# A change to a kernel

A Trainium2 kernel in raw Bass. Each change is traced through the code before it is run; then its result is given, and at the end why.

## The inputs

From the reference program:

~~~python
D_MODEL = 1024
BATCH = 1
SEQ = 256
DEPTH = 1
HEAD_DIM = 64
SWA_Q_HEADS = 8
SWA_KV_HEADS = 2
SWA_GROUP = SWA_Q_HEADS // SWA_KV_HEADS
WINDOW = 128
FOX_HEADS = 4
MLA_HEADS = 4
MLA_Q_RANK = 256
MLA_KV_RANK = 128
MLA_NOPE_DIM = 64
MLA_ROPE_DIM = 32
MLA_V_DIM = 64
ROPE_THETA = 10000.0
REL_BUCKETS = 32
REL_MAX_DIST = 128
D_FF = 2816
CONV_WIDTH = 3
Q_BLOCK = 128
EPS = 1e-6
NEG_INF = -1e30
SWA_WIDTH = SWA_Q_HEADS * HEAD_DIM
FOX_WIDTH = FOX_HEADS * HEAD_DIM
MLA_WIDTH = MLA_HEADS * MLA_V_DIM
MIX_WIDTH = SWA_WIDTH + FOX_WIDTH + MLA_WIDTH
SWA_COLS = (SWA_Q_HEADS + 2 * SWA_KV_HEADS) * HEAD_DIM
FOX_COLS = 3 * FOX_HEADS * HEAD_DIM + FOX_HEADS
MLA_COLS = MLA_Q_RANK + MLA_KV_RANK + MLA_ROPE_DIM
IN_COLS = SWA_COLS + FOX_COLS + MLA_COLS
MLA_QK_DIM = MLA_NOPE_DIM + MLA_ROPE_DIM
DEPTH_2 = 2
N_SB_HEADS = 8
N_MOBA_HEADS = 8
N_ATT_HEADS = N_SB_HEADS + N_MOBA_HEADS
ATT_W = N_ATT_HEADS * HEAD_DIM
SB_QBLOCK = 128
MOBA_BLOCK = 256
MOBA_TOPK = 3
NEG = -1e30
def setup_inputs(seed=0):
    out = dict(first_inputs(seed))
    for name, value in second_inputs(seed + 1).items():
        if name != "x":
            out[name + "_2"] = value
    return out
def setup_inputs(seed=0):
    import zlib
    import numpy as np
    out = dict(_drawn_inputs(seed))
    spreads = {}
    factors = {'swa_sinks': 3.27, 'conv_b': 2.961, 'ret_gn_2': 4.108}
    for name, (base, spread) in spreads.items():
        noise = np.random.default_rng([zlib.crc32(name.encode()), seed]).standard_normal(out[name].shape)
        drawn = base * np.exp(spread * noise) if base else spread * noise
        out[name] = __import__('jax').numpy.asarray(drawn.astype(out[name].dtype))
    for name, factor in factors.items():
        out[name] = (out[name] * factor).astype(out[name].dtype)
    return out
~~~

## The kernel

This version passes the check below. Parts that the changes do not touch are left out, as marked.

~~~python
import math
from contextlib import ExitStack
import concourse.bass as bass
import numpy as np
from concourse import mybir
F32 = mybir.dt.float32
F32R = mybir.dt.float32r
ACT = mybir.ActivationFunctionType
ALU = mybir.AluOpType
P = 128
S = 256
D = 1024
# ... lines 13 to 86 left out
    for at, steps_, f in ADA_STEPS:
# ... lines 88 to 125 left out
PRE, LATENT, GROUP, GROUP_F, POST, FFNPRE, FFNPOST, L0, L0F, L1, L1F, FINAL = range(12)
AHEAD = {FFNPRE: "up", L0: "qkv", L0F: "gu0", L1: "ret_in", L1F: "gu1"}
SPLIT_AHEAD = {norm: PH[name].chunk0 + 1 for norm, name in AHEAD.items()}
SPLITS = [LATENT, FFNPRE, L0, L0F, L1, L1F]
def nth(norm):
    return sum(bool(NORM_GROUPS[i]) for i in range(norm + 1))
# ... lines 132 to 137 left out
def groups_before(norm):
    return sum(len(NORM_GROUPS[i]) for i in range(norm))
def gathered_before(norm):
    return sum(additions(i, n) for i in range(norm) for n in NORM_GROUPS[i])
DEFERRED = (FFNPRE, L0, L0F, L1, L1F)
DEFERRED_CHUNKS = 3
ROW_STAGE = {FFNPRE: 0, L0: 1}
ZW = S + 2
def deferred_before(norm):
# ... lines 147 to 153 stand in the diff
    for g, n in enumerate(NORM_GROUPS[norm]):
        if k < at + n:
            return g
        at += n
FINAL_SPLIT = 6
HEADS1, HEADS2 = 16, 8
# ... lines 160 to 167 left out
def build(nc, dram):
    ctx = ExitStack()
    with ctx:
        def sb(name, n, dt=F32, parts=P):
            return ctx.enter_context(nc.sbuf_tensor(name, [parts, n], dt))
        def sem(name):
            return ctx.enter_context(nc.semaphore(name))
        raw = [sb(f"raw{i}", CHUNK) for i in range(RAW_SLOTS)]
        w_hi = [sb(f"w_hi{i}", CHUNK, F32R) for i in range(SPLIT_SLOTS)]
        w_lo = [sb(f"w_lo{i}", CHUNK, F32R) for i in range(SPLIT_SLOTS)]
        h_hi, h_lo = sb("h_hi", DT * ZW, F32R), sb("h_lo", DT * ZW, F32R)
        hid_hi, hid_lo = sb("hid_hi", FT * S, F32R), sb("hid_lo", FT * S, F32R)
        x = sb("x", DT * S)
        cols = sb("cols", NCOLS)
        ident, ones = sb("ident", P), sb("ones", S)
# ... lines 183 to 192 stand in the diff
        cond_silu = arena[:, ADA0 - D:ADA0]
        ada_raw = [arena[:, ADA0 + i * CHUNK:ADA0 + (i + 1) * CHUNK] for i in range(2)]
        def parts(table, end=ADA0 - D):
            at, out = 0, {}
            for name, n in table:
                out[name] = arena[:, at:at + n]
# ... lines 199 to 204 left out
        a2["rot"] = diag[:, 0:2 * S]
        rt["rot"] = rt["t"][:, 0:2 * S]
        x_rows, row_h = e0["sq"], e0["y"]
        def row_part(of, r, n):
            return of[:, r * D + n * 512:r * D + (n + 1) * 512]
        def turned_x(k):
            return (tra + att + sco[1:])[k % 5][:, 0:S]
# ... lines 212 to 220 left out
        psum = [ctx.enter_context(nc.psum_tensor(f"psum{i}", [P, 512], F32)) for i in range(8)]
        lin, sco, tra, att = psum[0:2], psum[2:4], psum[4:6], psum[6:8]
        ssum = sco[0][:, 0:6]
        turned, side = tra, att[1]
        def sums_bank(i):
            return {LATENT: side, FFNPRE: att[0], L0: att[0]}.get(i, sco[0])[:, 0:6]
        def spread_bank(i, g):
            return {LATENT: side, FFNPRE: att[1], L0: att[1]}.get(i, sco[1])[:, g * S:(g + 1) * S]
        x_in, x_rows_in = sem("x_in"), [sem(f"x_rows_in{i}") for i in range(2)]
        cols_in, tab1_in, tab2_in, tab3_in = (sem(n) for n in ("cols_in", "tab1_in", "tab2_in", "tab3_in"))
        onehot_in, ident_in, band_out, bias_in, y_out = sem("onehot_in"), sem("ident_in"), sem("band_out"), sem("bias_in"), sem("y_out")
        raw_in = [sem(f"raw_in{i}") for i in range(RAW_SLOTS)]
        hi_ready, split_ready, half_done = sem("hi_ready"), sem("split_ready"), sem("half_done")
        row_done = sem("row_done")
        lin_free = [sem(f"lin_free{i}") for i in range(2)]
        mla_units, v_rows, gate_turned = sem("mla_units"), sem("v_rows"), sem("gate_turned")
        rows_done, row_sq, row_copied, row_ms, row_root, row_diag, row_turned, row_x = (sem(n) for n in (
            "rows_done", "row_sq", "row_copied", "row_ms", "row_root", "row_diag", "row_turned", "row_x"))
        settled_conv, settled_qk = sem("settled_conv"), sem("settled_qk")
        mix_sq, mix_sum, mix_ms, mix_root, mix_fac, mix_hh, mix_tiles = (sem(n) for n in (
            "mix_sq", "mix_sum", "mix_ms", "mix_root", "mix_fac", "mix_hh", "mix_tiles"))
        mix_part, mla_scaled, swa_left, row_y = (sem(n) for n in ("mix_part", "mla_scaled", "swa_left", "row_y"))
        ada_in = [sem(f"ada_in{i}") for i in range(2)]
        ada_sum, ada_out, cond_in, cond_ready = (sem(n) for n in ("ada_sum", "ada_out", "cond_in", "cond_ready"))
        ones_filled, band_ps, band_ready = sem("ones_filled"), sem("band_ps"), sem("band_ready")
        sq_ready, ssum_ready = sem("sq_ready"), sem("ssum_ready")
        pre_sq, pre_ms, pre_root, pre_factor, pre_turned, pre_hh, pre_tiles = (sem(n) for n in (
# ... lines 248 to 254 stand in the diff
        rbc_copied, first_left, settled, first_products = (sem(n) for n in ("rbc_copied", "first_left", "settled", "first_products"))
        sq_added, busy_ready = sem("sq_added"), sem("busy_ready")
        x_gains, pool_tiles, rbc_twin = sem("x_gains"), sem("pool_tiles"), sem("rbc_twin")
        dve_chain, act_chain = sem("dve_chain"), sem("act_chain")
        rot_ready, rot_done, f_in, f_ln, f_ready = (sem(n) for n in (
            "rot_ready", "rot_done", "f_in", "f_ln", "f_ready"))
        scores, scores_read, exps, probs, trans, trans_out, pv, att_out, o_hi, o_tiles = (sem(n) for n in (
            "scores", "scores_read", "exps", "probs", "trans", "trans_out", "pv", "att_out", "o_hi", "o_tiles"))
        z_ready, z_masked, z_neg, z_exp, z_ln, lm_ready, z_sum, z_sticks, stick = (sem(n) for n in (
# ... lines 264 to 272 stand in the diff
                n = (unit + 1 - b) // 2
                if n > 0:
                    eng.wait_ge(lin_free[b], n)
        def unit_free(eng, ph, step, f):
            if ph.unit0 + f(step.j) >= 2:
                eng.wait_ge(lin_free[(ph.unit0 + f(step.j)) % 2], step.n(lambda c: (ph.unit0 + f(c)) // 2))
        def leave(ins, unit):
# ... lines 280 to 282 left out
        def over(ap, n):
            return ap.unsqueeze(1).to_broadcast([ap.shape[0], n, ap.shape[1]])
# ... lines 285 to 288 left out
        NORM = {
# ... lines 290 to 293 left out
        for i, layer, which in ((L0, 0, 0), (L0F, 0, 3), (L1, 1, 0), (L1F, 1, 3)):
            NORM[i] = (x[:, :], e0["sq"], e0["y"],
                       lambda k, i=i: gscale[:, 8 * (L0, L0F, L1, L1F).index(i) + k:8 * (L0, L0F, L1, L1F).index(i) + k + 1],
                       lambda k, layer=layer, which=which: mod_col(layer, which, k), hh, hl)
        RET_IN_AT = FT - DT
        NORM[L1] = NORM[L1][:5] + (hid_hi[:, RET_IN_AT * S:], hid_lo[:, RET_IN_AT * S:])
        Z_IN = {FFNPRE: (hid_hi, hid_lo), L0: (hid_hi, hid_lo), L0F: (hid_hi, hid_lo), L1: (h_hi, h_lo), L1F: (hid_hi, hid_lo)}
        Z_PARTS = {FFNPRE: ((0, DT, FT * S - DT * ZW),), L0: ((0, DT, 0),),
                   L0F: ((0, DT, FT * S - DT * ZW),), L1: ((0, DT, 0),), L1F: ((0, 5, 2 * DT * S), (5, DT, 4 * S))}
# ... lines 303 to 379 left out
        ret_rbc_of = lambda h: sco[1][:, h % 2 * S:h % 2 * S + S]
        def of_head(ap, n):
            return ap[:, n * 384:(n + 1) * 384]
        stick_bank = lambda n: (sco + tra)[n % 4][:, 0:384]
        def start_bank(ph, c, b):
            first = (sco, tra) if ph.name in ("up", "qkv") else (tra, att)
            return first[c][b] if c < 2 else lin[(ph.unit0 + 3 + b) % 2]
        SPARE = {"up": {5: att[0], 6: att[1]}, "gu0": {5: sco[0], 6: sco[1]}, "gu1": {5: sco[0], 6: sco[1]}}
# ... lines 388 to 402 left out
        def mix_cut(p):
            at = (MIX_AT + PAIR_TILE[p]) * S
            return slice(at, at + S)
        def ring(p):
            return slice(p % RING * S, (p % RING + 1) * S)
        def out_ready(eng, c, first, r, n):
            if (r, n) == (1, 1):
                eng.wait_ge(half_done, 2 * (PH["w_out"].chunk0 + c + 1))
            else:
                eng.wait_ge(mix_part, (1 if first == OUT_MLA else 4 if first == OUT_SWA else 7) + 2 * r + n)
# ... lines 413 to 419 stand in the diff
        @block.sync
        def _(sp):
            for r in range(2):
                cut = slice(r * D, (r + 1) * D)
                sp.dma_start(x_rows[:, cut], dram["x_rows"][:, cut]).then_inc(x_rows_in[r], 16)
            sp.dma_start(ident[:, :], dram["ident"]).then_inc(ident_in, 16)
# ... lines 426 to 444 left out
            def phase(ph):
                load = weights_of(ph)
                def one(step):
# ... lines 448 to 458 left out
                    if ph.name == "gu1" and step.j == 9:
                        sp.wait_ge(h_tiles, tiles_before(FINAL))
                        sp.wait_ge(ada_out, ada_before("gu1", 0))
# ... lines 462 to 483 left out
        def _(pool):
            added = [0]
            def add_squares(i):
                sq, k0 = NORM[i][1], 0
                for n in NORM_GROUPS[i]:
                    acc = sq[:, k0 * S:(k0 + 1) * S]
                    for k in range(k0 + 1, k0 + 1 + additions(i, n)):
# ... lines 491 to 493 left out
                        nc.gpsimd.tensor_tensor(acc, acc, sq[:, k * S:(k + 1) * S], ALU.add).then_inc(sq_added, 1)
                        added[0] += 1
                    k0 += n
            def hidden(step):
# ... lines 498 to 504 left out
                nc.gpsimd.tensor_tensor(hid_lo[:, cut], hid, hid_hi[:, cut].bitcast(F32), ALU.subtract).then_inc(hid_tiles, 1)
            def remainder(base):
                def one(step):
# ... lines 508 to 510 left out
                    nc.gpsimd.tensor_tensor(hid_lo[:, cut], ff["hid"][:, S * (j % 2):S * (j % 2) + S], hid_hi[:, cut].bitcast(F32),
                                            ALU.subtract).then_inc(hid_tiles, 1)
# ... lines 513 to 530 left out
            for i in range(len(NORM_GROUPS)):
# ... lines 532 to 537 left out
                if i == L1:
                    for h in range(RET_H):
                        pool.wait_ge(ret_sq, 2 * h + 2)
                        nc.gpsimd.tensor_tensor(rt["sq"][:, 0:512], rt["sq"][:, 0:512], rt["sq"][:, 512:1024], ALU.add)\
                            .then_inc(ret_added, 1)
                        pool.wait_ge(ret_added, 2 * h + 1)
                        nc.gpsimd.tensor_tensor(rt["sq"][:, 0:S], rt["sq"][:, 0:S], rt["sq"][:, S:2 * S], ALU.add).then_inc(ret_added, 1)
# ... lines 545 to 553 left out
        def _(act):
            chain = [0]
            def link(ins):
                chain[0] += 1
                ins.then_inc(act_chain, 1)
                act.wait_ge(act_chain, chain[0])
            def hi(chunk, step=None, ph=None, ahead=None):
                if chunk >= CHUNKS or chunk in SPLIT_AHEAD.values() and ahead is None:
                    return
                of, c = phase_of(chunk)
# ... lines 564 to 574 left out
            def square(i, k=0, n=1, src=None):
                to, at = NORM[i][1], slice(k * S, (k + n) * S)
                nc.scalar.activation(to[:, at], NORM[i][0][:, at] if src is None else src, ACT.Square).then_inc(sq_ready, n)
            def warm_root(i):
                nc.scalar.activation(warm[:, i:i + 1], ones[:, 0:1], ACT.Sqrt)
            def root(i):
                n = 2 * len(NORM_GROUPS[i])
                act.wait_ge(ms_ready, nth(i))
                nc.scalar.activation(stat[:, 6:6 + n], stat[:, 0:n], ACT.Sqrt).then_inc(root_ready, 1)
            def round_tile(i, k):
                _, _, tmp, _, shift, dst, _ = NORM[i]
                cut = slice(k * S, (k + 1) * S)
                act.wait_ge(t_ready, scaled_before(i) + k + 1)
# ... lines 588 to 597 left out
            nc.scalar.activation(busy[:, :], ones[:, :], ACT.Copy).then_inc(busy_ready, 1)
            for r in range(2):
                act.wait_ge(x_rows_in[r], 16)
                nc.scalar.activation(row_part(row_h, r, 0), row_part(x_rows, r, 0), ACT.Square, scale=D ** -0.5,
                                     accum_out=row_stat[:, 28 + r:29 + r]).then_inc(pre_sq, 1)
# ... lines 603 to 609 left out
            nc.scalar.activation(row_stat[:, 6:8], row_stat[:, 0:2], ACT.Sqrt).then_inc(pre_root, 1)
            act.wait_ge(pre_factor, 1)
            nc.scalar.activation(row_part(row_h, 0, 0), row_part(x_rows, 0, 0), ACT.Identity, scale=row_stat[:, 24:25]).then_inc(pre_first_row, 1)
# ... lines 613 to 693 left out
            def leave_rows(r):
                to = a1["gate"][:, S + r * P:S + r * P + P].rearrange("p (a b) -> p a b", a=4)
# ... lines 696 to 732 left out
            nc.scalar.activation(a, a, ACT.Ln, bias=ones[:, 0:1]).then_inc(f_ln, 1)
# ... lines 734 to 763 left out
            def round_shift(i, part=0):
                act.wait_ge(gain_ready, (L0, L0F, L1, L1F).index(i) + 1)
                nc.scalar.activation(z_shift(i, 0, part), shifts(i, part), ACT.Copy).then_inc(z_shift_hi, 1)
            def mix_squares(ph):
                for r in range(2):
                    for n in range(2):
# ... lines 770 to 775 left out
                        nc.scalar.activation(e0["sq"][:, (2 * r + n) * 512:(2 * r + n + 1) * 512], mix_row(r, n), ACT.Square,
                                             scale=D ** -0.5, accum_out=row_stat[:, at:at + 1]).then_inc(row_sq, 1)
                act.wait_ge(row_ms, 1)
                nc.scalar.activation(row_stat[:, 6:8], row_stat[:, 0:2], ACT.Sqrt).then_inc(row_root, 1)
            def row_squares(ph, i):
                stage = ROW_STAGE[i]
                for r in range(2):
                    for n in range(2):
# ... lines 784 to 788 left out
                        nc.scalar.activation(e0["sq"][:, (2 * r + n) * 512:(2 * r + n + 1) * 512], row_bank(ph, r, n)[:, :], ACT.Square,
                                             scale=D ** -0.5, accum_out=row_stat[:, at:at + 1]).then_inc(row_sq, 1)
                act.wait_ge(row_ms, stage + 1)
                nc.scalar.activation(row_stat[:, 6:8], row_stat[:, 0:2], ACT.Sqrt).then_inc(row_root, 1)
# ... lines 793 to 808 left out
            def start_deferred(i):
# ... lines 810 to 816 left out
                act.wait_ge(rbc_ready, nth(i))
                nc.scalar.activation(rbc_copy(i), spread_bank(i, 0), ACT.Copy).then_inc(rbc_copied, 1)
# ... lines 819 to 936 left out
            def qkv_unit(c):
                finished(ph, c)
                bank = lin[(ph.unit0 + c) % 2]
                if c == DEFERRED_CHUNKS:
                    act.wait_ge(h_tiles, tiles_before(L0F))
                if c < 8:
                    to = a2["qk"[c % 4 // 2]][:, (2 * (c // 4) + c % 2) * 512:(2 * (c // 4) + c % 2 + 1) * 512]
# ... lines 944 to 950 left out
            def stick_ln(n):
                act.wait_ge(z_exp, n + 1)
                nc.scalar.activation(of_head(a2["e"], n), of_head(a2["e"], n), ACT.Ln, bias=ones[:, 0:1]).then_inc(z_ln, 1)
# ... lines 954 to 967 left out
            def copy_moba(p):
                for h in range(2):
                    act.wait_ge(trans, HEADS1 + 2 * p + h + 1)
                    nc.scalar.activation(turned2(p, h), tra[h][:, 0:384], ACT.Copy).then_inc(trans_out, 1)
# ... lines 972 to 1040 left out
            def swiglu(ph, norm):
# ... lines 1042 to 1061 left out
                def round_settled(c):
                    act.wait_ge(first_products, DEFERRED_CHUNKS * int(norm == L1F) + c + 1)
# ... lines 1064 to 1072 left out
                steps(act, ph.n, 10 if ph.name == "gu1" else 8, 1, step_)
# ... lines 1074 to 1099 left out
            def ret_unit(c):
                bank = lin[(ph.unit0 + c) % 2]
                finished(ph, c)
                if c < 16:
                    j = c - 8
                    h, r = j // 2, j % 2
                    if r and h < DEFERRED_CHUNKS:
                        act.wait_ge(ret_rot, turns.index(h) + 1)
                        act.wait_ge(settled, 2 * DEFERRED_CHUNKS * (deferred_before(L1) + 1))
# ... lines 1109 to 1116 left out
            def ret_squares(h):
                for m in range(2):
                    act.wait_ge(ret_o, 2 * h + m + 1)
                    if h:
                        act.wait_ge(ret_ssum, h)
                    nc.scalar.activation(rt["sq"][:, 512 * m:512 * m + 512], ret_bank(h)[m][:, :], ACT.Square).then_inc(ret_sq, 1)
# ... lines 1123 to 1128 left out
            for c in range(4, ph.n + 1):
# ... lines 1130 to 1135 left out
                if at_rstd(c) is not None:
                    h = at_rstd(c)
                    st = ret_stat[:, 32 * (h % 2):32 * (h % 2) + 32]
                    act.wait_ge(ret_ms, h + 1)
                    nc.scalar.activation(st[:, 6:8], st[:, 0:2], ACT.Sqrt).then_inc(ret_root, 1)
# ... lines 1141 to 1163 left out
            nc.scalar.activation(e0["sq"][:, 0:S], tra[0][:, 0:S], ACT.Copy).then_inc(rbc_copied, 1)
        @block.tensor
        def _(pe):
# ... lines 1167 to 1207 left out
            def by_wide_row(ph, c, midway=None, rhs=(h_hi, h_lo), k0=0, hooks={}):
# ... lines 1209 to 1211 left out
                for r in range(2):
# ... lines 1213 to 1217 left out
                    for k in range(4):
# ... lines 1219 to 1222 left out
                        w = slice(k * 512, (k + 1) * 512)
                        t = (k0 + k + 4 * (c % 2)) * S + r * P
                        nc.tensor.matmul(bank[:, :], rhs[0][:, t:t + P], whi[:, w], start=first and k == 0, stop=False,
                                         skip_group_check=True)
                        nc.tensor.matmul(bank[:, :], rhs[0][:, t:t + P], wlo[:, w], start=False, stop=False, skip_group_check=True)
                        ins = nc.tensor.matmul(bank[:, :], rhs[1][:, t:t + P], whi[:, w], start=False, stop=not first and k == 3,
                                               skip_group_check=True)
# ... lines 1230 to 1233 left out
            def keep_busy(n, bank=tra[1]):
                for _ in range(n):
                    nc.tensor.matmul(bank[:, 0:S], busy[:, 0:P], busy[:, :], start=True, stop=True)
            def sums(i, wait=0, bank=tra[1], first=True, last=True):
                sq, k0, added = NORM[i][1], 0, gathered_before(i)
                keep_busy(wait, bank)
                for g, n in enumerate(NORM_GROUPS[i]):
# ... lines 1241 to 1243 left out
                    for k in todo[:-1] * first + todo[-1:] * last:
                        pe.wait_ge(sq_ready, scaled_before(i) + k + 1)
                        if gathered and k == k0:
                            pe.wait_ge(sq_added, added)
                        opens = k == 0
                        for r in range(2):
                            ins = nc.tensor.matmul(sums_bank(i)[:, 2 * g + r:2 * g + r + 1], sq[:, k * S + r * P:k * S + r * P + P], ones[:, 0:1],
                                                   start=opens and r == 0, stop=k0 + n == norm_tiles(i) and k == todo[-1] and r == 1,
                                                   skip_group_check=True)
# ... lines 1253 to 1271 stand in the diff
            pe.wait_ge(busy_ready, 1)
            keep_busy(20, lin[1])
            pe.wait_ge(ident_in, 16)
            def turn_x(k):
                for r in range(2):
                    if r == 0 and k < 4:
                        pe.wait_ge(pre_first_row, 1)
                    else:
                        pe.wait_ge(pre_rows, 1 if k < 4 else 2 + r)
                    ins = nc.tensor.transpose(turned_x(k)[:, r * P:(r + 1) * P], row_h[:, r * D + k * P:r * D + (k + 1) * P], ident[:, :])
# ... lines 1282 to 1334 left out
            def value_rows(c, after):
                whi, wlo = weights(ph.chunk0 + c, Step(c), ph)
                for r in range(2):
# ... lines 1338 to 1340 left out
                    for k in range(4):
# ... lines 1342 to 1348 left out
                        ins = nc.tensor.matmul(out, h_lo[:, t:t + P], whi[:, w], start=False, stop=c == ROWS1 and k == 3,
                                               skip_group_check=True)
# ... lines 1351 to 1401 left out
            def rotate_keys():
# ... lines 1403 to 1405 left out
                rotate(tra[0], a1["perm"], a1["kr"]).then_inc(rot_ready, 1)
# ... lines 1407 to 1590 left out
            def deferred_phase(name, i, sums_at, rhs=None, k0=lambda c: 0, spread_at=0):
                ph = PH[name]
                if i != FFNPRE:
                    pe.wait_ge(z_shift_lo, z_parts_before(i) + len(Z_PARTS[i]))
                hooks = {sums_at: lambda: sums(i)}
                start_chunk(ph, 0, i, {} if i in ROW_STAGE else hooks)
                start_chunk(ph, 1, i, {spread_at: lambda: spread(i), **(hooks if i in ROW_STAGE else {})})
                units_done(pe, ph.unit0)
                start_chunk(ph, 2, i)
                pe.wait_ge(first_left, DEFERRED_CHUNKS * (deferred_before(i) + 1))
                if i != L0:
                    by_feature(ph, Step(3), (h_tiles, tiles_before(i)), rhs=rhs, k0=k0, free=False)
            def swiglu_phase(name, i, sums_at, spread_at=0):
                ph = PH[name]
                deferred_phase(name, i, sums_at, spread_at=spread_at)
                steps(pe, ph.n, 8, 1, lambda s: by_feature(ph, s) if s.i is not None or s.j >= 4 else None)
# ... lines 1607 to 1717 left out
            def out_part(c, tiles, hooks={}):
# ... lines 1719 to 1724 left out
                for n, (k, b) in enumerate((k, b) for k in tiles for b in range(2)):
# ... lines 1726 to 1730 left out
                    cut, t = slice(at * P, at * P + P), slice(k * S, (k + 1) * S)
# ... lines 1732 to 1735 left out
            out_part(0, range(0, 4), {0: run((moba_turn, 2)), 6: run((moba_values, 0), (moba_values, 1))})
            out_part(1, range(0, 4), {1: run((moba_turn, 3))})
            moba_values(2)
            moba_values(3)
            out_part(0, range(4, 8))
            out_part(1, range(4, 8))
# ... lines 1742 to 1751 stand in the diff
                out = sco[h % 2]
                pe.wait_ge(ret_rot, max(turns.index(h), turns.index(RET_H + h)) + 1)
                if h >= 2:
                    pe.wait_ge(ret_inner, h - 1)
                for kt, (a, b) in enumerate(((0, S), (S, 384))):
                    for d in range(2):
                        t = (2 * h + d) * S
                        ins = nc.tensor.matmul(out[:, a:b], rt["k"][:, t + kt * P:t + kt * P + P], rt["q"][:, t + kt * P:t + S],
                                               start=kt == 0 and d == 0, stop=kt == 1 and d == 1, skip_group_check=True)
                ins.then_inc(ret_s, 1)
            def ret_values(h):
                inner = rt["inner"][:, h * 384:(h + 1) * 384]
                pe.wait_ge(ret_inner, h + 1)
                pe.wait_ge(v_centred, h + 1)
                if h >= 2:
                    pe.wait_ge(ret_t, h - 1)
                for f in range(4):
                    o = ret_bank(h)[f // 2][:, f % 2 * S:f % 2 * S + S]
                    v = slice(h * RET_DV + f * P, h * RET_DV + f * P + P)
                    nc.tensor.matmul(o, rv[:, 0, v], inner[:, 0:S], start=f % 2 == 0, stop=False, skip_group_check=True)
                    ins = nc.tensor.matmul(o[:, P:S], rv[:, 1, v], inner[:, S:384], start=False, stop=f % 2 == 1, skip_group_check=True)
                    if f % 2:
                        ins.then_inc(ret_o, 1)
            def ret_sums(h):
                pe.wait_ge(ret_inner, RET_H)
                pe.wait_ge(ret_added, 2 * h + 2)
                for r in range(2):
                    ins = nc.tensor.matmul(ssum[:, r:r + 1], rt["sq"][:, r * P:r * P + P], ones[:, 0:1],
                                           start=r == 0, stop=r == 1, skip_group_check=True)
                ins.then_inc(ret_ssum, 1)
# ... lines 1782 to 1791 stand in the diff
                if ph.row(c):
                    by_wide_row(ph, c, sums_of, ret_rhs, ret_at)
                else:
                    by_feature(ph, Step(c), midway=sums_of, rhs=ret_rhs, k0=lambda c: ret_at)
                if c in AT_SCORES:
                    ret_scores(AT_SCORES[c])
                if at_spread(c) is not None:
                    ret_spread(at_spread(c))
                if at_values(c) is not None:
                    ret_values(at_values(c))
# ... lines 1802 to 1808 stand in the diff
        def _(dve):
            chain = [0]
            def link(ins):
                chain[0] += 1
                ins.then_inc(dve_chain, 1)
                dve.wait_ge(dve_chain, chain[0])
            tt, stt, ts = nc.vector.tensor_tensor, nc.vector.scalar_tensor_tensor, nc.vector.tensor_scalar
            def lo(chunk, step=None, ph=None, ahead=None):
                if chunk >= CHUNKS or chunk in SPLIT_AHEAD.values() and ahead is None:
                    return
                of, c = phase_of(chunk)
                at = (lambda f: f(chunk)) if step is None else (lambda f: step.n(lambda c: f(ph.chunk0 + c + 1)))
                s = chunk % SPLIT_SLOTS
                for half, (a, b) in enumerate(of.halves(c)):
# ... lines 1823 to 1825 left out
                    tt(w_lo[s][:, a:b], raw[chunk % RAW_SLOTS][:, a:b], w_hi[s][:, a:b].bitcast(F32), ALU.subtract)\
                        .then_inc(split_ready, 1)
            def rstd(i):
                sizes = NORM_GROUPS[i]
                n = 2 * len(sizes)
                dve.wait_ge(ssum_ready, nth(i))
# ... lines 1832 to 1844 stand in the diff
                link(nc.vector.reciprocal(r, st[:, 6:6 + n]))
                link(tt(a, r, m, ALU.mult))
                link(tt(a, a, r, ALU.mult))
                link(stt(st[:, 24:24 + n], a, -3.0, r, ALU.add, ALU.mult))
            def scale_tile(i, k):
                src, _, tmp, gain_ = NORM[i][:4]
                cut = slice(k * S, (k + 1) * S)
                return stt(tmp[:, cut], src[:, cut], gain_(k), spread_bank(i, group_of(i, k)), ALU.mult, ALU.mult)
            def scale_tiles(i, then):
                dve.wait_ge(rbc_ready, nth(i))
                n = norm_tiles(i)
                for k in range(n + 1):
                    if k < n:
                        scale_tile(i, k).then_inc(t_ready, 1)
                    if k:
                        then(k - 1)
            def tiles_of(i):
                _, _, tmp, _, shift, hi_, lo_ = NORM[i]
                def rest_of(k):
                    cut = slice(k * S, (k + 1) * S)
                    dve.wait_ge(hh_ready, tiles_before(i) + k + 1)
                    if shift(k) is None:
                        ins = tt(lo_[:, cut], tmp[:, cut], hi_[:, cut].bitcast(F32), ALU.subtract)
                    else:
                        ins = stt(lo_[:, cut], tmp[:, cut], shift(k), hi_[:, cut].bitcast(F32), ALU.add, ALU.subtract)
# ... lines 1870 to 1884 left out
            def row_residual(ph, i, gain_):
                stage = ROW_STAGE[i]
                dve.wait_ge(row_sq, 4 * (stage + 1))
                stt(row_stat[:, 0:2], row_stat[:, 28:30], EPS, row_stat[:, 30:32], ALU.add, ALU.add).then_inc(row_ms, 1)
                refine(row_root, stage + 1, row_stat, 2)
                for r in range(2):
                    ts(row_diag_of(r), ident[:, :], row_stat[:, 24 + r:25 + r], -0.5, ALU.mult, ALU.mult).then_inc(row_diag, 1)
# ... lines 1892 to 1897 left out
                for k in range(DT):
                    if k % 2 == 0:
                        dve.wait_ge(row_turned, DT // 2 * stage + k // 2 + 1)
                    cut = slice(k * S, (k + 1) * S)
                    stt(x[:, cut], turned_rows(k), gain_(k), x[:, cut], ALU.mult, ALU.add).then_inc(row_x, 1)
# ... lines 1903 to 1905 left out
            def piece(step, f):
# ... lines 1907 to 1909 left out
                for b in range(2):
                    w = ada_raw[slot][:, b * D:(b + 1) * D]
                    ins = nc.vector.tensor_tensor_reduce(w, w, cond_silu, 1.0, 0.0, ALU.mult, ALU.add, sums[:, b:b + 1])
                ins.then_inc(ada_sum, 1)
                dve.wait_ge(ada_sum, step.n(lambda c: f(c) + 1))
                tt(mod[:, bass.ds(step.n(lambda c: 2 * f(c)), 2)], sums, cols[:, bass.ds(step.n(lambda c: o + 2 * f(c)), 2)],
                   ALU.add).then_inc(ada_out, 1)
# ... lines 1917 to 1919 left out
            nc.vector.memset(ones[:, :], 1.0).then_inc(ones_filled, 1)
            for r in range(2):
                dve.wait_ge(x_rows_in[r], 16)
                own = row_part(x_rows, r, 1)
                ins = nc.vector.tensor_tensor_reduce(row_part(row_h, r, 1), own, own, 1.0 / D, 0.0, ALU.mult, ALU.add,
                                                     row_stat[:, 30 + r:31 + r])
# ... lines 1926 to 1946 stand in the diff
                dve.wait_ge(pre_hh, k + 1)
                stt(h_lo[:, cut], turned_x(k), col("pre", k), h_hi[:, cut].bitcast(F32), ALU.mult, ALU.subtract).then_inc(pre_tiles, 1)
            def rotary(n, tile, cos, sin, nt):
                dve.wait_ge(rot_ready, n + 1)
                rot = ROT_BANK[n][:, 0:nt * S]
                link(tt(v3(tile, nt), v3(tile, nt), over(cos, nt), ALU.mult))
                tmp = ROT_TMP[n]
                link(tt(v3(tmp, nt), v3(rot, nt), over(sin, nt), ALU.mult))
                tt(tile, tile, tmp, ALU.add).then_inc(rot_done, 1)
            ROT_BANK = [tra[0], side] + att + att
            ROT_TMP = [a1["f_q"], a1["f_k"]] + [a2["rot"]] * 4
            def score_pair(p):
                for h in range(2):
# ... lines 1960 to 1966 left out
                    nc.vector.tensor_tensor_reduce(s[:, 0:P], sco[h][:, 0:P], head["bias"][0], 1.0, first, ALU.add, ALU.max, top[:, 0:1])
                    link(nc.vector.tensor_tensor_reduce(s[:, P:384], sco[h][:, P:384], head["bias"][1], 1.0, first, ALU.add, ALU.max,
                                                        top[:, 1:2]))
                    ts(pair_stats(p, "neg")[:, 2 * h:2 * h + 2], top, -1.0, None, ALU.mult).then_inc(scores_read, 1)
            def weigh_pair(p):
                dve.wait_ge(exps, 2 * p + 2)
                total, part = pair_stats(p, "sum"), pair_stats(p, "part")
                if heads1[2 * p]["sink"] is not None:
                    total = pair_stats(p, "total")
                    link(tt(total, pair_stats(p, "sum"), pair_stats(p, "sink"), ALU.add))
# ... lines 1977 to 1987 left out
            def mixed_rest(p):
                dve.wait_ge(mix_hh, p + 1)
                stt(hid_lo[:, mix_cut(p)], a1["mixed"][:, ring(p)], col("group", PAIR_TILE[p]), hid_hi[:, mix_cut(p)].bitcast(F32),
                    ALU.mult, ALU.subtract).then_inc(mix_tiles, 1)
# ... lines 1992 to 1997 left out
            def mix_factors(first):
                at, n = 32 * first, 2 if first else 4
                refine(mix_root, first + 1, mix_stat[:, at:at + 32], n)
                ts(mix_stat[:, at + 28:at + 28 + n], mix_stat[:, at + 24:at + 24 + n], -0.5, None, ALU.mult).then_inc(mix_fac, 1)
# ... lines 2002 to 2059 left out
            ts(a1["f_k"], g, col("fsel", 2), col("fsel", 3), ALU.mult, ALU.add).then_inc(f_ready, 1)
# ... lines 2061 to 2087 left out
            def gain(i):
# ... lines 2089 to 2092 left out
                stt(gscale[:, 8 * n:8 * n + 8], mod[:, at:at + 8], 1.0, col("norms2", 8 * n, 8), ALU.add, ALU.mult).then_inc(gain_ready, 1)
                dve.wait_ge(gain_ready, n + 1)
            def shift_rest(i, part=0):
                dve.wait_ge(z_shift_hi, z_parts_before(i) + part + 1)
                tt(z_shift(i, 1, part), shifts(i, part), z_shift(i, 0, part).bitcast(F32), ALU.subtract).then_inc(z_shift_lo, 1)
            def norm_deferred(i):
# ... lines 2099 to 2106 left out
                def scale(k):
                    cut = slice(k * S, (k + 1) * S)
                    stt(tmp[:, cut], x[:, cut], gain_(k), rbc_copy(i), ALU.mult, ALU.mult).then_inc(t_ready, 1)
# ... lines 2110 to 2217 left out
            def stick_mask(n):
                dve.wait_ge(z_ready, n + 1)
                tt(of_head(a2["z"], n), stick_bank(n), a2["strict"], ALU.add).then_inc(z_masked, 1)
            def stick_negative(n):
                dve.wait_ge(z_masked, n + 1)
                z = of_head(a2["z"], n)
                stt(of_head(a2["e"], n), z, -1.0, z, ALU.mult, ALU.min).then_inc(z_neg, 1)
            def stick_softplus(n):
                dve.wait_ge(z_ln, n + 1)
                e = of_head(a2["e"], n)
                stt(e, of_head(a2["z"], n), 0.0, e, ALU.max, ALU.add).then_inc(lm_ready, 1)
            def stick_rest(n):
                dve.wait_ge(z_sum, n + 1)
                tt(of_head(a2["z"], n), stick_bank(n), of_head(a2["z"], n), ALU.add).then_inc(z_sticks, 1)
            def rotate_heads(r):
                rotary(2 + r, rotated(r), a2["cos"], a2["sin"], 2)
            def pair_to_split(j):
                dve.wait_ge(o_hi, j + 1)
                cut = slice(j * S, (j + 1) * S)
                tt(hid_lo[:, cut], att[(PAIRS1 + j) % 2][:, 0:S], hid_hi[:, cut].bitcast(F32), ALU.subtract).then_inc(o_tiles, 1)
            def score_moba(p):
                for h in range(2):
# ... lines 2240 to 2246 left out
                    ts(pair_stats(p, "neg")[:, 2 * h:2 * h + 2], top, -1.0, None, ALU.mult).then_inc(scores_read, 1)
# ... lines 2248 to 2320 left out
            def swiglu(ph, base, i):
# ... lines 2322 to 2332 left out
                for c in range(DEFERRED_CHUNKS):
# ... lines 2334 to 2339 left out
                    stt(ff["hid"][:, cut], settled_tile(i, c, 1), shift_sum(i, c, 1), ff["g"][:, cut], ALU.add, ALU.mult).then_inc(first_products, 1)
                steps(dve, ph.n, 14 if ph.name == "gu1" else 8, 2, one)
# ... lines 2342 to 2371 left out
            def ret_rotary(c):
                bank = v3(lin[(ph.unit0 + c) % 2][:, :], 2)
                to = v3(rt["q" if c < 4 else "k"][:, c % 4 * 512:c % 4 * 512 + 512], 2)
                rot = v3(rt["rot"], 2)
                if c < DEFERRED_CHUNKS:
                    dve.wait_ge(settled, 2 * DEFERRED_CHUNKS * deferred_before(L1) + 2 * c + 2)
                    dve.wait_ge(ret_rot, turns.index(c))
                    for by, out_ in (("cos", to), ("sin", rot)):
                        for b in range(2):
                            ins = stt(out_[:, b, :], settled_tile(L1, c, b), shift_sum(L1, c, b), rt[by], ALU.add, ALU.mult)
                    ins.then_inc(ret_first, 1)
                    dve.wait_ge(ret_first, c + 1)
                else:
                    dve.wait_ge(half_done, 2 * (ph.chunk0 + c + 1))
                    link(tt(to, bank, over(rt["cos"], 2), ALU.mult))
                    leave(tt(rot, bank, over(rt["sin"], 2), ALU.mult), ph.unit0 + c)
                    dve.wait_ge(lin_free[(ph.unit0 + c) % 2], (ph.unit0 + c) // 2 + 1)
                tt(to[:, 0, :], to[:, 0, :], rot[:, 1, :], ALU.subtract)
                tt(to[:, 1, :], to[:, 1, :], rot[:, 0, :], ALU.add).then_inc(ret_rot, 1)
            def ret_decay(h):
                dve.wait_ge(ret_s, h + 1)
                tt(rt["inner"][:, h * 384:(h + 1) * 384], sco[h % 2][:, 0:384], rt["decay"][:, h * 384:(h + 1) * 384], ALU.mult)\
                    .then_inc(ret_inner, 1)
            def ret_centre(h):
                units_done(dve, ph.unit0 + 8 + 2 * h + 2)
                mean = v_sums[:, 16 + 2 * (h % 2):18 + 2 * (h % 2)]
                link(ts(mean, v_sums[:, 2 * h:2 * h + 2], 1.0 / RET_DV, None, ALU.mult))
                for r in range(2):
                    v = v3(rt["v"], 2)[:, r, h * RET_DV:(h + 1) * RET_DV]
                    ins = ts(v, v, mean[:, r:r + 1], None, ALU.subtract)
                ins.then_inc(v_centred, 1)
            def ret_rstd(h):
# ... lines 2404 to 2416 stand in the diff
                    dve.wait_ge(ret_hh, 2 * (h - 1))
                link(nc.vector.tensor_copy(rt["rb"], ret_rbc_of(h)))
                for m in range(2):
                    dve.wait_ge(ret_o, 2 * h + m + 1)
                    t = rt["t"][:, D * (h % 2) + 512 * m:D * (h % 2) + 512 * m + 512]
                    ins = tt(v3(t, 2), v3(ret_bank(h)[m][:, :], 2), over(rt["rb"], 2), ALU.mult)
                ins.then_inc(ret_t, 1)
            def ret_gate(h):
# ... lines 2425 to 2427 left out
                for m in range(2):
                    units_done(dve, ph.unit0 + 16 + 2 * h + m + 1)
                    for f in (2 * m, 2 * m + 1):
                        cut = slice(f * S, (f + 1) * S)
                        ins = stt(t[:, cut], t[:, cut], col("gn", 4 * h + f), g[:, cut], ALU.mult, ALU.mult)
                    ins.then_inc(ret_y, 1)
                for m in range(2):
                    to = slice((4 * h + 2 * m) * S, (4 * h + 2 * m) * S + 512)
                    dve.wait_ge(ret_hh, 2 * h + m + 1)
                    tt(hid_lo[:, to], t[:, 512 * m:512 * m + 512], hid_hi[:, to].bitcast(F32), ALU.subtract).then_inc(ret_tiles, 2)
# ... lines 2438 to 2476 left out
            dve.wait_ge(rbc_ready, nth(FINAL))
            for k in range(0, FINAL_SPLIT, 2):
                dve.wait_ge(x_gains, k + 2)
                y = v3(e0["y"][:, k * S:(k + 2) * S], 2)
                tt(y, y, over(spread_bank(FINAL, 0), 2), ALU.mult).then_inc(x_tiles, 2)
# ... lines 2482 to 2584 left out
    at = [D * part + D // 2 * kind for kind in range(2) for part in range(2)]
# ... lines 2586 to 2631 left out
~~~

## The check

Each version is built for the chip and then run in the instruction-level simulator with its race detector on. The run must end, and the outputs must be finite and agree with the reference within bounds. A version can fail by a data race, a semaphore race, a deadlock, NaN or inf, wrong values, a read of memory that it has not written, or a refusal by the build. The simulator fills memory that was never written with NaN and refuses most reads of bytes that still belong to an earlier tile.

## Change 1, to the kernel above

~~~diff
--- before.py
+++ after.py
@@ -147,7 +147,7 @@
     return sum(i < norm for i in DEFERRED)
 def additions(norm, n):
     if norm in DEFERRED:
-        return 5 if norm == L0F else 6
+        return 7
     return max(n - 1 - 3, 0)
 def group_of(norm, k):
     at = 0
@@ -183,10 +183,12 @@
         mod = sb("mod", 96)
         gscale = sb("gscale", 32)
         ada_sums = sb("ada_sums", 4)
-        diag = sb("diag", 6 * P)
+        diag = sb("diag", 4 * P)
         stat, warm, row_stat = sb("stat", 32), sb("warm", 16), sb("row_stat", 32)
         mix_stat = sb("mix_stat", 64)
         busy = sb("busy", S, F32R)
+        ident_r, factor = sb("ident_r", P, F32R), sb("factor", 8, F32R)
+        ret_factor = sb("ret_factor", 8, F32R)
         head_stat = sb("head_stat", 3 * 16)
         ret_stat, v_sums = sb("ret_stat", 2 * 32), sb("v_sums", 24)
         arena = sb("arena", ARENA)
@@ -248,7 +250,7 @@
             "pre_sq", "pre_ms", "pre_root", "pre_factor", "pre_turned", "pre_hh", "pre_tiles"))
         pre_first_row, pre_rows = sem("pre_first_row"), sem("pre_rows")
         ms_ready, root_ready = sem("ms_ready"), sem("root_ready")
-        diag_ready, rbc_ready, t_ready = sem("diag_ready"), sem("rbc_ready"), sem("t_ready")
+        factor_ready, rbc_ready, t_ready = sem("factor_ready"), sem("rbc_ready"), sem("t_ready")
         hh_ready, h_tiles, x_tiles = sem("hh_ready"), sem("h_tiles"), sem("x_tiles")
         first_in, first_hi, first_lo = [sem(f"first_in{q}") for q in range(2)], sem("first_hi"), sem("first_lo")
         gain_ready, z_shift_hi, z_shift_lo, z_hh, z_tiles = (sem(n) for n in ("gain_ready", "z_shift_hi", "z_shift_lo", "z_hh", "z_tiles"))
@@ -264,9 +266,9 @@
             "z_ready", "z_masked", "z_neg", "z_exp", "z_ln", "lm_ready", "z_sum", "z_sticks", "stick"))
         conv_in, conv_tap, gelu_ready, hid_ready, hid_hh, hid_tiles = (sem(n) for n in (
             "conv_in", "conv_tap", "gelu_ready", "hid_ready", "hid_hh", "hid_tiles"))
-        ret_rot, ret_s, ret_inner, v_centred, ret_o, ret_sq, ret_added, ret_ssum, ret_ms, ret_root, ret_diag, ret_rbc = (
+        ret_rot, ret_s, ret_inner, v_centred, ret_o, ret_sq, ret_added, ret_ssum, ret_ms, ret_root, ret_factors, ret_rbc = (
             sem(n) for n in ("ret_rot", "ret_s", "ret_inner", "v_centred", "ret_o", "ret_sq", "ret_added", "ret_ssum", "ret_ms",
-                             "ret_root", "ret_diag", "ret_rbc"))
+                             "ret_root", "ret_factors", "ret_rbc"))
         ret_t, ret_y, ret_hh, ret_tiles, ret_first = (sem(n) for n in ("ret_t", "ret_y", "ret_hh", "ret_tiles", "ret_first"))
         def units_done(eng, unit):
             for b in range(2):
@@ -413,7 +415,7 @@
         mix_factor = lambda g, r: mix_stat[:, 32 * (g == FOX_OUT) + 28 + 2 * (g == SWA_OUT) + r:32 * (g == FOX_OUT) + 29 + 2 * (g == SWA_OUT) + r]
         def turned_rows(k):
             return (tra + att)[k // 2][:, k % 2 * S:k % 2 * S + S]
-        row_diag_of = lambda r: diag[:, (4 + r) * P:(5 + r) * P]
+        row_diag_of = lambda r: diag[:, r * P:(r + 1) * P]
         def rotated(r):
             return a2["q" if r < 2 else "k"][:, (4 + r % 2 * 2) * S:(6 + r % 2 * 2) * S]
         block = ctx.enter_context(nc.Block())
@@ -1253,19 +1255,23 @@
                     k0 += n
                 if last:
                     ins.then_inc(ssum_ready, 1)
+            def over_partitions(bank, r, of, c):
+                out = bank[:, r * P:(r + 1) * P]
+                nc.tensor.matmul(out, of[:, c:c + 1].to_broadcast([P, P]), ident_r[:, :], start=True, stop=False, skip_group_check=True)
+                return nc.tensor.matmul(out, of[:, c + 4:c + 5].to_broadcast([P, P]), ident_r[:, :], start=False, stop=True,
+                                        skip_group_check=True)
             def spread(i):
+                pe.wait_ge(factor_ready, nth(i))
                 for g in range(len(NORM_GROUPS[i])):
                     for r in range(2):
-                        pe.wait_ge(diag_ready, 2 * (groups_before(i) + g) + r + 1)
-                        at = slice((2 * g + r) * P, (2 * g + r + 1) * P)
-                        ins = nc.tensor.matmul(spread_bank(i, g)[:, r * P:(r + 1) * P], ones[:, 0:P], diag[:, at], start=True, stop=True)
+                        ins = over_partitions(spread_bank(i, g), r, factor, 2 * g + r)
                 ins.then_inc(rbc_ready, 1)
             def norm(i, wait=8, chain=14, bank=tra[1]):
                 sums(i, wait, bank, first=False)
                 keep_busy(chain, bank)
                 spread(i)
                 for r in range(2):
-                    ins = nc.tensor.matmul(tra[0][:, r * P:(r + 1) * P], ones[:, 0:P], diag[:, r * P:(r + 1) * P], start=True, stop=True)
+                    ins = over_partitions(tra[0], r, factor, r)
                 ins.then_inc(rbc_twin, 1)
             def rotate(bank, perm, src):
                 return nc.tensor.matmul(bank[:, 0:S], perm, src, start=True, stop=True)
@@ -1742,10 +1748,10 @@
             for c in (2, 3):
                 by_feature(ph, Step(c), rhs=o_rhs)
             pe.wait_ge(scores_read, HEADS1 + HEADS2)
-            swiglu_phase("gu0", L0F, 10)
+            swiglu_phase("gu0", L0F, 14, spread_at=4)
             down_phase("dn0", FT)
             ret_rhs, ret_at = (hid_hi, hid_lo), RET_IN_AT
-            deferred_phase("ret_in", L1, 8, ret_rhs, lambda c: ret_at)
+            deferred_phase("ret_in", L1, 9, ret_rhs, lambda c: ret_at, spread_at=2)
             ph = PH["ret_in"]
             rv = v3(rt["v"], 2)
             def ret_scores(h):
@@ -1782,10 +1788,9 @@
             def ret_spread(h):
                 if h:
                     pe.wait_ge(ret_t, h)
+                pe.wait_ge(ret_factors, h + 1)
                 for r in range(2):
-                    pe.wait_ge(ret_diag, 2 * h + r + 1)
-                    ins = nc.tensor.matmul(ret_rbc_of(h)[:, r * P:(r + 1) * P], ones[:, 0:P], diag[:, r * P:(r + 1) * P],
-                                           start=True, stop=True)
+                    ins = over_partitions(ret_rbc_of(h), r, ret_factor, 2 * (h % 2) + r)
                 ins.then_inc(ret_rbc, 1)
             for c in range(4, ph.n):
                 sums_of = (lambda h=at_sums(c): ret_sums(h)) if at_sums(c) is not None else None
@@ -1802,7 +1807,7 @@
             ph = PH["ret_o"]
             for c in range(ph.n):
                 by_feature(ph, Step(c), (ret_tiles, 0) if c == 0 else None, rhs=(hid_hi, hid_lo))
-            swiglu_phase("gu1", L1F, 8)
+            swiglu_phase("gu1", L1F, 9, spread_at=2)
             down_phase("dn1", 2 * FT)
             norm(FINAL)
         @block.vector
@@ -1832,13 +1837,18 @@
                 for g, nt in enumerate(sizes):
                     ins = ts(stat[:, 2 * g:2 * g + 2], sums_bank(i)[:, 2 * g:2 * g + 2], 1.0 / (nt * P), EPS, ALU.mult, ALU.add)
                 ins.then_inc(ms_ready, 1)
-                refine(root_ready, nth(i), stat, n)
                 if nth(i) > 1:
                     dve.wait_ge(rbc_ready, nth(i) - 1)
-                else:
-                    dve.wait_ge(ident_in, 16)
-                for c in range(n):
-                    ts(diag[:, c * P:(c + 1) * P], ident[:, :], stat[:, 24 + c:25 + c], -0.5, ALU.mult, ALU.mult).then_inc(diag_ready, 1)
+                refine_rounded(root_ready, nth(i), stat, n, factor, 0, factor_ready)
+            def refine_rounded(ready, count, st, n, to, c, done):
+                m, r, a, f = st[:, 0:n], st[:, 12:12 + n], st[:, 18:18 + n], st[:, 24:24 + n]
+                dve.wait_ge(ready, count)
+                link(nc.vector.reciprocal(r, st[:, 6:6 + n]))
+                link(stt(a, r, -0.5, m, ALU.mult, ALU.mult))
+                link(tt(a, a, r, ALU.mult))
+                link(stt(f, a, 1.5, r, ALU.add, ALU.mult))
+                link(nc.vector.tensor_copy(to[:, c:c + n], f))
+                tt(to[:, c + 4:c + 4 + n], f, to[:, c:c + n].bitcast(F32), ALU.subtract).then_inc(done, 1)
             def refine(ready, count, st, n):
                 m, r, a = st[:, 0:n], st[:, 12:12 + n], st[:, 18:18 + n]
                 dve.wait_ge(ready, count)
@@ -1926,21 +1936,24 @@
             link(ins)
             dve.wait_ge(pre_sq, 2)
             stt(row_stat[:, 0:2], row_stat[:, 28:30], EPS, row_stat[:, 30:32], ALU.add, ALU.add).then_inc(pre_ms, 1)
-            m, s, a, factor = row_stat[:, 0:2], row_stat[:, 12:14], row_stat[:, 18:20], row_stat[:, 24:26]
+            m, s, a, scales = row_stat[:, 0:2], row_stat[:, 12:14], row_stat[:, 18:20], row_stat[:, 24:26]
             dve.wait_ge(pre_root, 1)
             link(nc.vector.reciprocal(s, row_stat[:, 6:8]))
             link(stt(a, s, -0.5, m, ALU.mult, ALU.mult))
             link(tt(a, a, s, ALU.mult))
-            stt(factor, a, 1.5, s, ALU.add, ALU.mult).then_inc(pre_factor, 1)
+            stt(scales, a, 1.5, s, ALU.add, ALU.mult).then_inc(pre_factor, 1)
             dve.wait_ge(pre_factor, 1)
             for r, n in ((1, 0), (0, 1), (1, 1)):
-                ts(row_part(row_h, r, n), row_part(x_rows, r, n), factor[:, r:r + 1], 1.0, ALU.mult, ALU.mult).then_inc(pre_rows, 1)
+                ts(row_part(row_h, r, n), row_part(x_rows, r, n), scales[:, r:r + 1], 1.0, ALU.mult, ALU.mult).then_inc(pre_rows, 1)
             def first_quarter(q):
                 dve.wait_ge(hi_ready if q % 2 else first_hi, q // 2 + 1)
                 tt(w_lo[0][:, q * 512:(q + 1) * 512], raw[0][:, q * 512:(q + 1) * 512], w_hi[0][:, q * 512:(q + 1) * 512].bitcast(F32),
                    ALU.subtract).then_inc(split_ready if q % 2 else first_lo, 1)
             dve.wait_ge(cols_in, 16)
             for k in range(DT):
+                if k == 5:
+                    dve.wait_ge(ident_in, 16)
+                    nc.vector.tensor_copy(ident_r[:, :], ident[:, :])
                 if k % 2 == 0:
                     first_quarter(k // 2)
                 cut = slice(k * S, (k + 1) * S)
@@ -2404,13 +2417,9 @@
                 st = ret_stat[:, 32 * (h % 2):32 * (h % 2) + 32]
                 dve.wait_ge(ret_ssum, h + 1)
                 ts(st[:, 0:2], ssum[:, 0:2], 1.0 / RET_DV, GN_EPS, ALU.mult, ALU.add).then_inc(ret_ms, 1)
-                refine(ret_root, h + 1, st, 2)
-                if h:
-                    dve.wait_ge(ret_rbc, h)
-                else:
-                    dve.wait_ge(rbc_ready, nth(L1))
-                for r in range(2):
-                    ts(diag[:, r * P:(r + 1) * P], ident[:, :], st[:, 24 + r:25 + r], -0.5, ALU.mult, ALU.mult).then_inc(ret_diag, 1)
+                if h >= 2:
+                    dve.wait_ge(ret_rbc, h - 1)
+                refine_rounded(ret_root, h + 1, st, 2, ret_factor, 2 * (h % 2), ret_factors)
             def ret_scale(h):
                 dve.wait_ge(ret_rbc, h + 1)
                 if h >= 2:
~~~

### Trace

1. Hunks in order.
- `additions` returns 7 for every deferred norm (was 5 or 6): `sq_added` counts.
- `diag` shrinks from 6*P to 4*P. New F32R tensors are `ident_r` (128 columns), `factor` (8) and `ret_factor` (8).
- `diag_ready` becomes `factor_ready`; `ret_diag` becomes `ret_factors`.
- `row_diag_of` moves to diag columns 0:256.
- `over_partitions` is new; `spread` and the twin in `norm` use it.
- `gu0` hooks move 10 to 14 with spread 4; `ret_in` 8 to 9 with spread 2; `gu1` 8 to 9 with spread 2.
- `ret_spread` waits once and reads `ret_factor`.
- `rstd` uses `refine_rounded`, with the `rbc_ready` wait moved ahead.
- The local `factor` is renamed `scales`; `ident_r` is written at k == 5.
- `ret_rstd` gets a wait for h >= 2 only.

2. Additions. The Pool loop is `range(k0 + 1, k0 + 1 + additions(i, n))`. With k0 = 0 this runs k = 1..7, so the last read is sq columns 7*256:8*256, the eighth tile. A deferred norm scales x, which has DT = 8 tiles, and the earlier count of 6 needs one group of at least 7, so one group of 8 fits. `gathered_before` uses the same function, so PE's `sq_added` target moves with Pool's 7 increments. The `todo` list and Pool's own waits are left out; the shape `k == k0` with `todo[-1]` gives one remaining tile, opened by k == 0, r == 0 and stopped at r == 1. Could ACT reuse sq before Pool has read tile 7? PE waits for the last `sq_added` before raising `ssum_ready`, so that signal now covers Pool's reads too.

3. Arithmetic of the factor. The old diagonal was -0.5*(m*r*r - 3)*r. The new lines give a = -0.5*r*m, then a*r, then (a + 1.5)*r, the same Newton step with the same sign and no factor lost. The high part is `tensor_copy` into F32R and the low part is f minus that, so their sum keeps f to nearly fp32. Each read after write has a `link` between; the last `tt` raises `done`.

4. Columns. For n = 2 the high columns are 0:2 and the low 4:6. For n = 4 they are 0:4 and 4:8. Could n be 6, overlapping? `spread_bank` places g at g*S of a 512-column bank, and the old diagonals for norms ended at 4*P where the row diagonals began, so g stops at 1. For ret, h = 0 gives 0:2 and 4:6; h = 1 gives 2:4 and 6:8; both within 8.

5. The matmul. Stationary is `of[:, c:c+1]` repeated over 128 columns, moving is the identity: out[m, n] = sum over k of factor[k]*I[k, n] = factor[n] on every partition. That is what ones times diag gave. Both operands are F32R in SBUF, both produced by instructions that write F32R, and the output is 128 fp32 columns of PSUM. A zero column step in the stationary operand is a plain element step; the Trainium skill (SBUF, on operand partitions) requires dim 0 to step one row, which it does. Whether the builder objects to it cannot be settled from the printed lines.

6. Accumulation bits. r = 0 runs start True then False onto columns 0:128; r = 1 then starts on columns 128:256 of the same bank. The PSUM page of the Trainium skill says a start clears bits over the bank but no data. The r = 0 pair has finished, so nothing later adds to it. Group g = 1 and the twin in `tra[0]` follow the same sequence.

7. Who writes `ident_r`? DVE, at k == 5 of the PRE loop, after `ident_in` reaches 16. It has no increment of its own. PE's first read is behind `factor_ready`, raised by a much later DVE instruction after several linked ones. DVE is a strict FIFO by the skill's ScalarE/VectorE statement, and tiles 5 to 7 of `pre_tiles` and a reciprocal chain lie between. The identity DMA is third in the sync queue and depends on nothing, so the new wait cannot hang. It also replaces the removed `else` wait in `rstd`, for the later `ts` uses of ident.

8. Reuse of `factor`. DVE waits `rbc_ready` >= nth(i) - 1 before the chain that writes it. `spread(i-1)` raises that with its last matmul, after all its reads. For i = FINAL the twin reads after `rbc_ready`, but no later `rstd` follows. PE raised `ssum_ready` for i after the earlier spread, so moving the wait earlier adds no cycle.

9. Reuse of `ret_factor`. h = 0 and 1 write fresh slots. h = 2 waits `ret_rbc` >= 1, which is the end of spread 0; h = 3 waits >= 2, the end of spread 1. PE waits `ret_factors` >= h + 1, one increment per head. The dropped `ret_rbc >= h` wait guarded only the shared diagonal; `ret_scale(h)` still waits h + 1 before it reads the bank, and `ret_spread` keeps `ret_t >= h` before overwriting it.

10. Row diagonals now overlap `a2["rot"]` = diag[:, 0:512]. Does a rotary write land under a PE read? In stage 1 DVE waits `row_turned` up to 8 in total before its last `row_x`, so PE has consumed both diagonals; the layer's rotary writes on the same DVE queue come after. Stage 0 reads end at `row_turned` 4, before stage 1 writes. Norms no longer touch diag, so the old neighbour at 0:4P is gone. The size 4*P = 512 still covers 2*S.

11. Moved hooks. A chunk has 2048 columns, 16 products of 128, so position 14 exists if the hidden enumeration matches; position 10 existed before. Could sums at 14 of chunk 0 hang because DVE waits for `ssum_ready` before providing tile 7? FFNPRE and L0 place sums in chunk 1, after all of chunk 0, through the same `deferred_phase`. Could spread at 4 of chunk 1 hang on chunk 1's weights? Chunk 1 is exactly what `SPLIT_AHEAD` names, and for row-stage norms both hooks lie within chunk 1, so its split must precede `rstd`. `start_chunk` and `norm_deferred` are left out, so this leans on that shared use.

12. Banks at the hooks. For gu0, `start_bank` gives tra, att, then lin; sums use sco[0], spread sco[1]. PE has waited `scores_read` for 24 units. ret_in and gu1 use the same banks. No collision appears.

13. Names. `factor` is now the SBUF tensor for the closure in `rstd`; the local rebinding is renamed on all its printed uses. Space falls: diag gives back 1024 bytes and 576 are added.

14. Weighing. No fault follows from the printed lines. The riskiest new access is PE reading `ident_r`, closed by `pe.wait_ge(factor_ready, nth(i))` behind the in-order DVE copy; next are the moved hooks, whose helpers are hidden. The forecast is that the version passes.

Verdict before the run: it passes the check (chance of passing: 82 in 100).

### Result

The version passed the check.

## Why change 1 passed

A near version was refused by the build:

~~~text
AssertionError: ran out of SBUF while allocating tensor arena (dt.float32[128, 17152]); need 68608B, have 68096B (base=161248, top=229344)
  line 2637, in kernel: program(nc, arrays)
  line 2631, in program: build(nc, dram)
  line 194, in build: arena = sb("arena", ARENA)
  line 172, in sb: return ctx.enter_context(nc.sbuf_tensor(name, [parts, n], dt))
~~~

From that version to this one:

~~~diff
--- before.py
+++ after.py
@@ -184,5 +184,5 @@
         gscale = sb("gscale", 32)
         ada_sums = sb("ada_sums", 4)
-        diag = sb("diag", 6 * P)
+        diag = sb("diag", 4 * P)
         stat, warm, row_stat = sb("stat", 32), sb("warm", 16), sb("row_stat", 32)
         mix_stat = sb("mix_stat", 64)
@@ -416,5 +416,5 @@
         def turned_rows(k):
             return (tra + att)[k // 2][:, k % 2 * S:k % 2 * S + S]
-        row_diag_of = lambda r: diag[:, (4 + r) * P:(5 + r) * P]
+        row_diag_of = lambda r: diag[:, r * P:(r + 1) * P]
         def rotated(r):
             return a2["q" if r < 2 else "k"][:, (4 + r % 2 * 2) * S:(6 + r % 2 * 2) * S]
@@ -1937,13 +1937,13 @@
             dve.wait_ge(pre_sq, 2)
             stt(row_stat[:, 0:2], row_stat[:, 28:30], EPS, row_stat[:, 30:32], ALU.add, ALU.add).then_inc(pre_ms, 1)
-            m, s, a, factor = row_stat[:, 0:2], row_stat[:, 12:14], row_stat[:, 18:20], row_stat[:, 24:26]
+            m, s, a, scales = row_stat[:, 0:2], row_stat[:, 12:14], row_stat[:, 18:20], row_stat[:, 24:26]
             dve.wait_ge(pre_root, 1)
             link(nc.vector.reciprocal(s, row_stat[:, 6:8]))
             link(stt(a, s, -0.5, m, ALU.mult, ALU.mult))
             link(tt(a, a, s, ALU.mult))
-            stt(factor, a, 1.5, s, ALU.add, ALU.mult).then_inc(pre_factor, 1)
+            stt(scales, a, 1.5, s, ALU.add, ALU.mult).then_inc(pre_factor, 1)
             dve.wait_ge(pre_factor, 1)
             for r, n in ((1, 0), (0, 1), (1, 1)):
-                ts(row_part(row_h, r, n), row_part(x_rows, r, n), factor[:, r:r + 1], 1.0, ALU.mult, ALU.mult).then_inc(pre_rows, 1)
+                ts(row_part(row_h, r, n), row_part(x_rows, r, n), scales[:, r:r + 1], 1.0, ALU.mult, ALU.mult).then_inc(pre_rows, 1)
             def first_quarter(q):
                 dve.wait_ge(hi_ready if q % 2 else first_hi, q // 2 + 1)
@@ -1953,4 +1953,5 @@
             for k in range(DT):
                 if k == 5:
+                    dve.wait_ge(ident_in, 16)
                     nc.vector.tensor_copy(ident_r[:, :], ident[:, :])
                 if k % 2 == 0:
~~~

The tightest place is SBUF space, and `diag = sb("diag", 4 * P)` keeps it. Before the change, `diag` took 6 × 128 × 4 = 3072 bytes per partition. The change adds `ident_r` (512 bytes), `factor` (32) and `ret_factor` (32), 576 in all. The near version added these and kept `6 * P`. Its message gives 229344 − 161248 = 68096 bytes left, against 17152 × 4 = 68608 for `arena`, so it is 512 short. Shrinking `diag` returns 1024 bytes, which leaves 69120 and a spare of 512. The rule, that `arena` must fit in what is left, comes from the message.

The smaller `diag` stays in bounds because `row_diag_of` now takes `diag[:, r * P:(r + 1) * P]`, and the norms and `ret_rstd` no longer write there. `a2["rot"]` needs 2*S = 512 columns, exactly 4*P. It shares columns with the row diagonals, but DVE waits for `row_turned` up to 8 before its last `row_x`, ahead of the layer's rotary writes.

The near version also lacked the `scales` rename and the `ident_in` wait before the `ident_r` copy. Its local `factor` would have replaced the F32R tensor that `rstd` is meant to write. The build stopped first, so both are not run.

On a chip. No chip run of this version is shown, and a pass in the simulator leaves that open.

The trace in hindsight. The forecast was right. Steps 7 to 10 carried the verdict by closing the reuse of `ident_r`, `factor`, `ret_factor` and `diag`. Step 13 had the deciding space figures, 1024 bytes returned against 576 added, a net fall of 448. It did not show how thin the margin was: by the message, the spare goes from 64 to 512 bytes.

Step 2 rested partly on hidden Pool waits and the hidden `todo`. Step 4 inferred the group count, and step 11 relied on hidden `start_chunk` and `norm_deferred` and on a guess at 16 products. The pass settles step 5's doubt whether the builder takes the broadcast F32R stationary operand, and the hang doubts of step 11 in the simulator only.

To carry over. When a change adds SBUF tensors ahead of a large fixed arena, add up the bytes added and returned, since a few hundred can decide the build. When a buffer is shrunk to pay for them, recheck each remaining slice of it and who now shares those columns.
